# A change to a kernel

A Trainium2 kernel in Tile. Each change is traced through the code before it is run; then its result is given, and at the end why.

## The inputs

From the reference program:

~~~python
D_MODEL = 1024
BATCH = 1
SEQ = 256
DEPTH = 2
GRID_W = 64
CTX_LEN = 256
N_EVEN = (DEPTH + 1) // 2
N_ODD = DEPTH // 2
N_MOD = 9
NORM_EPS = 1e-6
MACARON = 0.5
FFN_HIDDEN = 256 * ((8 * D_MODEL // 3 + 255) // 256)
DA_HEADS = D_MODEL // 128
DA_HEAD_DIM = 64
DA_WIDTH = DA_HEADS * 2 * DA_HEAD_DIM
DA_SUBLN_EPS = 1e-5
Q_BLOCK = 128
ROPE_BASE = 10000.0
SSD_HEAD_DIM = 64
SSD_INNER = D_MODEL
SSD_HEADS = SSD_INNER // SSD_HEAD_DIM
SSD_GROUPS = 2
SSD_STATE = 128
SSD_CONV = 5
SSD_CHUNK = 128
SSD_CONV_DIM = SSD_INNER + 2 * SSD_GROUPS * SSD_STATE
SSD_NORM_EPS = 1e-5
SSD_DT_MIN = 0.001
SSD_DT_MAX = 0.1
EVEN_IN = 3 * DA_WIDTH + SSD_INNER + SSD_CONV_DIM + 2 * SSD_HEADS
EVEN_OUT = DA_WIDTH + SSD_INNER
TM_HEAD = 64
TM_HEADS = D_MODEL // TM_HEAD
TM_DECAY_LORA = 64
TM_AAA_LORA = 64
TM_MV_LORA = 32
TM_GATE_LORA = 160
TM_GN_EPS = 64e-5
kernel_name = 'hybrid_diffattn_ssd_rwkv7_macaron_dit'
_first_inputs = setup_inputs
_narrow_inputs = setup_inputs
~~~

The reference program's inputs, by name, type and shape:

~~~text
x: float32 [1, 256, 1024]
c: float32 [1, 1024]
ctx: float32 [1, 256, 1024]
c_ctx: float32 [1024]
ada_w: float32 [2, 1024, 9216]
ada_b: float32 [2, 9216]
norm_w: float32 [2, 6, 1024]
ffn_w_in: float32 [2, 2, 1024, 5632]
ffn_w_out: float32 [2, 2, 2816, 1024]
ev_w_in: float32 [1, 1024, 5664]
ev_w_out: float32 [1, 2048, 1024]
da_lambda: float32 [1, 4, 64]
da_subln: float32 [1, 128]
ssd_conv_w: float32 [1, 5, 1536]
ssd_conv_b: float32 [1, 1536]
ssd_dt_bias: float32 [1, 2, 16]
ssd_a_log: float32 [1, 2, 16]
ssd_d: float32 [1, 16]
ssd_norm: float32 [1, 1024]
tm_mu: float32 [1, 6, 1024]
tm_w_r: float32 [1, 1024, 1024]
tm_w_k: float32 [1, 1024, 1024]
tm_w_v: float32 [1, 1024, 1024]
tm_w_o: float32 [1, 1024, 1024]
tm_w0: float32 [1, 2, 1024]
tm_w1: float32 [1, 2, 1024, 64]
tm_w2: float32 [1, 2, 64, 1024]
tm_a0: float32 [1, 2, 1024]
tm_a1: float32 [1, 2, 1024, 64]
tm_a2: float32 [1, 2, 64, 1024]
tm_g1: float32 [1, 1024, 160]
tm_g2: float32 [1, 160, 1024]
tm_k_k: float32 [1, 1024]
tm_k_a: float32 [1, 1024]
tm_r_k: float32 [1, 1024]
tm_ln_w: float32 [1, 1024]
tm_ln_b: float32 [1, 1024]
tm_v0: float32 [0, 1024]
tm_v1: float32 [0, 1024, 32]
tm_v2: float32 [0, 32, 1024]
~~~

## The kernel

This version passes the check below. Parts that the changes do not touch are left out, as marked.

~~~python
from contextlib import ExitStack
import math
import numpy as np
import concourse.bass as bass
import concourse.tile as tile
from concourse import mybir
F32 = mybir.dt.float32
F32R = mybir.dt.float32r
AF = mybir.ActivationFunctionType
ALU = mybir.AluOpType
AX = mybir.AxisListType
PSUM = bass.MemoryType.PSUM
D = 1024
T = 512
NF = 2816
NMOD = 9
class Weights:
    def __init__(self, K, ahead_raw, ahead_split):
        self.K, self.items = K, []
        self.n_raw = self.n_split = self.n_used = 0
        self.raw, self.parts = {}, {}
        self.ahead_raw, self.ahead_split = ahead_raw, ahead_split
        self.limit = None
    def add(self, key, src, shape, pool=None):
        self.items.append((key, src, shape, pool))
    def _load(self):
        key, src, shape, pool = self.items[self.n_raw]
        t = self.K.raw.tile([128, shape[0], shape[1]], F32, tag="raw", name="raw")
        if isinstance(src, list):
            n = shape[1] // len(src)
            for j, a in enumerate(src):
# ... lines 32 to 34 left out
        self.raw[self.n_raw] = t
        self.n_raw += 1
    def _split(self):
        K, i = self.K, self.n_split
        key, src, shape, pool = self.items[i]
        raw = self.raw.pop(i)
        p, tag = (K.w, "w") if pool is None else (K.wx, "wx")
        hi = p.tile([128, shape[0], shape[1]], F32R, tag=tag, name="whi")
        lo = p.tile([128, shape[0], shape[1]], F32R, tag=tag, name="wlo")
        K.nc.scalar.copy(out=hi, in_=raw)
        K.nc.vector.tensor_tensor(out=lo, in0=raw, in1=hi.bitcast(F32), op=ALU.subtract)
        self.parts[i] = (hi, lo)
        self.n_split += 1
    def run_ahead(self, n_split=None):
        n = len(self.items) if self.limit is None else self.limit
        want = min(n, self.n_used + (self.ahead_split if n_split is None else n_split))
        while self.n_split < want:
            while self.n_raw <= self.n_split:
                self._load()
            self._split()
        while self.n_raw < min(n, self.n_split + self.ahead_raw):
            self._load()
    def get(self, key, ahead=None):
        assert self.items[self.n_used][0] == key, (self.items[self.n_used][0], key)
        i = self.n_used
        self.n_used += 1
        if self.n_split <= i:
            self.n_used = i
            self.run_ahead(1)
            self.n_used = i + 1
        self.run_ahead(ahead)
        return self.parts.pop(i)
class Kern:
    def __init__(self, ctx, tc, ins, out):
        self.ctx, self.tc, self.nc, self.ins, self.out = ctx, tc, tc.nc, ins, out
        nc = self.nc
        P = lambda name, bufs, **kw: ctx.enter_context(tc.tile_pool(name=name, bufs=bufs, **kw))
# ... lines 72 to 78 stand in the diff
        self.open_stream()
    def open_stream(self):
        from contextlib import ExitStack
        self.stream = ExitStack()
        P = lambda name, bufs: self.stream.enter_context(self.tc.tile_pool(name=name, bufs=bufs, side="right", reuse_waits="tile"))
        self.htp, self.raw, self.w = P("ht", 1), P("raw", 5), P("w", 8)
        self.hth = self.htp.tile([128, 8, T], F32R, name="hth")
        self.htl = self.htp.tile([128, 8, T], F32R, name="htl")
# ... lines 87 to 95 stand in the diff
        elif len(shape) == 3:
            v = v.rearrange("p (a b c) -> p a b c", a=shape[0], b=shape[1])
        return v
    def setup(self):
        nc, i = self.nc, self.ins
        self.ident = self.const.tile([128, 128], F32, name="ident")
        ones = self.const.tile([128, 128], F32, name="ones")
        self.ones = ones
        nc.gpsimd.memset(ones, 1.0)
        nc.gpsimd.affine_select(out=self.ident, in_=ones, pattern=[[-1, 128]], compare_op=ALU.is_equal,
                                fill=0.0, base=0, channel_multiplier=1)
        self.mhalf = self.const.tile([128, 16], F32, name="mhalf")
        nc.gpsimd.memset(self.mhalf, -0.5)
        rows = self.const.tile([16, 128], F32, name="crows")
        nc.sync.dma_start(out=rows[0:8, :], in_=i["c"].rearrange("b (k p) -> (b k) p", p=128))
        nc.sync.dma_start(out=rows[8:16, :], in_=i["c_ctx"].rearrange("(k p) -> k p", p=128))
        cs = self.const.tile([16, 128], F32, name="csilu")
# ... lines 113 to 121 stand in the diff
            nc.sync.dma_start(out=br[0:72, :], in_=i["ada_b"][l].rearrange("(m p) -> m p", p=128))
            nc.sync.dma_start(out=br[72:120, :], in_=i["norm_w"][l].rearrange("s (k p) -> (s k) p", p=128))
            pb = self.bank((120,))
            nc.tensor.transpose(pb, br[0:120, :], self.ident[0:120, 0:120])
            c = self.const.tile([128, 120], F32, name=f"cols{l}")
            nc.vector.tensor_copy(c, pb)
            self.bc.append(c[:, 0:72].rearrange("p (m k) -> p m k", m=9))
            self.nwc.append(c[:, 72:120].rearrange("p (s k) -> p s k", s=6))
    def load_x(self, tt):
        x = self.tmp.tile([128, D], F32, tag="xt", name="xt", bufs=2)
        if self.first:
            src = self.ins["ctx" if tt < 2 else "x"][0, (tt % 2) * 128:(tt % 2) * 128 + 128, :]
        else:
# ... lines 135 to 165 stand in the diff
            w = self.nwc[l][:, 2 * s, :].unsqueeze(2).to_broadcast([128, 8, 2])
            nc.vector.scalar_tensor_tensor(out=o, in0=o, scalar=1.0, in1=w, op0=ALU.add, op1=ALU.mult)
            self.g[l, s] = o
        else:
            w = self.nwc[l][:, 2 * s + 1, :].unsqueeze(2).to_broadcast([128, 8, 2])
# ... lines 171 to 177 stand in the diff
    def ada_gate(self, l, s):
        nc = self.nc
        o = self.gt[l, s]
        t = self.gate_pool.tile([128, 2, D], F32, tag="gate", name="gate", bufs=1)
        for r in range(2):
            for h in range(2):
                ps = self.bank((4, 128))
                for k in range(4):
                    nc.tensor.transpose(ps[:, k, :], o[:, 4 * h + k, r:r + 1].to_broadcast([128, 128]), self.ident)
                nc.scalar.copy(out=t[:, r, 512 * h:512 * h + 512], in_=ps.rearrange("p a b -> p (a b)"))
        self.gate[l, s] = t
    def rstd(self, src, eps, n, junk):
        nc = self.nc
        ss = self.small.tile([128, 1], F32, tag="ss", name="ss")
        nc.scalar.activation(out=junk, in_=src, func=AF.Square, accum_out=ss)
        ms = self.small.tile([128, 1], F32, tag="ms", name="ms")
        nc.gpsimd.tensor_scalar(out=ms, in0=ss, scalar1=1.0 / n, scalar2=eps, op0=ALU.mult, op1=ALU.add)
        r = self.small.tile([128, 1], F32, tag="rstd", name="rstd")
        nc.gpsimd.tensor_tensor(out=r, in0=ms, in1=self.mhalf[:, 0:1], op=ALU.pow)
        return r
    def pre(self, tt, l, s, x):
        nc, r = self.nc, (1 if tt < 2 else 0)
        xn = self.tmp.tile([128, D], F32, tag="xn", name="xn")
        rs = self.rstd(x, 1e-6, D, xn)
        nc.vector.tensor_scalar(out=xn, in0=x, scalar1=rs, scalar2=None, op0=ALU.mult)
        hf = self.tmp.tile([128, 8, 128], F32, tag="hf", name="hf")
        g, sh = self.g[l, s], self.sh[l, s]
        for h in range(2):
            ps = self.bank((4, 128))
            for k in range(4):
                nc.tensor.transpose(ps[:, k, :], xn[:, (4 * h + k) * 128:(4 * h + k + 1) * 128], self.ident)
            for k in range(4):
                kk = 4 * h + k
                nc.vector.tensor_scalar(out=hf[:, kk, :], in0=ps[:, k, :], scalar1=g[:, kk, r:r + 1],
                                        scalar2=sh[:, kk, r:r + 1], op0=ALU.mult, op1=ALU.add)
        c = slice(tt * 128, tt * 128 + 128)
        nc.scalar.copy(out=self.hth[:, :, c], in_=hf)
        nc.vector.tensor_tensor(out=self.htl[:, :, c], in0=hf, in1=self.hth[:, :, c].bitcast(F32), op=ALU.subtract)
    def post(self, tt, l, s, y, x, keep=True):
        nc, r = self.nc, (1 if tt < 2 else 0)
        xn = self.tmp.tile([128, D], F32, tag="xn", name="xn")
        rs = self.rstd(y, 1e-6, D, xn)
        nc.vector.scalar_tensor_tensor(out=y, in0=y, scalar=rs, in1=self.gate[l, s][:, r, :], op0=ALU.mult, op1=ALU.mult)
        nc.vector.tensor_tensor(out=x, in0=x, in1=y, op=ALU.add)
        if keep:
            nc.sync.dma_start(out=self.xres[tt * 128:tt * 128 + 128, :], in_=x)
    def mm3(self, out, wh, wl, xh, xl, start, stop):
        mm = self.nc.tensor.matmul
        mm(out, lhsT=wh, rhs=xh, start=start, stop=False)
# ... lines 227 to 233 stand in the diff
                for u in range(2):
                    for kh in range(2):
# ... lines 236 to 241 stand in the diff
                        self.W.add(("out", l, s, hf, k),
                                   wo[k * 128:k * 128 + 256, hf * 512:hf * 512 + 512].rearrange("(k p) c -> p k c", p=128), (2, 512))
            else:
                for j, k in enumerate(range(m0, m0 + n)):
                    self.W.add(("fin", l, s, k), wo[k * 128:k * 128 + 128, :].rearrange("p (a c) -> p a c", a=2), (2, 512),
                               pool="wx" if j < 2 else None)
    def ffn_in(self, l, s, m, c0, n, gh, gl):
        nc = self.nc
        sg = []
        for u in range(2):
            ws = [self.W.get(("in", l, s, m, u, kh)) for kh in range(2)]
            for q in range(2):
                ps = self.bank((n,))
                for k in range(8):
# ... lines 256 to 261 stand in the diff
                    sg.append(t)
                else:
                    t = sg[q]
                    nc.vector.tensor_tensor(out=t[:, 0:n], in0=t[:, 0:n], in1=ps, op=ALU.mult)
                    a = self.gp.tile([128, T], F32R, tag="g", name="gh")
                    b = self.gp.tile([128, T], F32R, tag="g", name="gl")
                    nc.scalar.copy(out=a[:, 0:n], in_=t[:, 0:n])
                    nc.vector.tensor_tensor(out=b[:, 0:n], in0=t[:, 0:n], in1=a[:, 0:n].bitcast(F32), op=ALU.subtract)
                    gh.append(a)
                    gl.append(b)
    def ffn(self, l, s, tts, epi):
        nc = self.nc
# ... lines 274 to 283 stand in the diff
                    for k in range(0, nk, 2):
                        wh, wl = self.W.get(("out", l, s, hf, m0 + k))
                        for q in range(2):
                            for t in range(len(tts)):
                                ts = slice(t * 128, t * 128 + 128)
                                self.mm3(acc[t], gh[k + q][:, ts], gl[k + q][:, ts], wh[:, q, :], wl[:, q, :],
                                         k + q == 0, k + q == nk - 1)
                    for t in range(len(tts)):
                        ya = self.ya[:, t, hf * 512:hf * 512 + 512]
                        if p == 0:
                            nc.scalar.copy(out=ya, in_=acc[t])
                        else:
                            nc.vector.tensor_tensor(out=ya, in0=ya, in1=acc[t], op=ALU.add)
            else:
                ws = [self.W.get(("fin", l, s, m0 + k), ahead=nk - 1 - k) for k in range(nk)]
                order = list(range(2, nk)) + [0, 1]
                prev = None
                for t, tt in enumerate(tts):
                    ts = slice(t * 128, t * 128 + 128)
                    x = self.load_x(tt)
                    acc = [self.bank() for _ in range(2)]
                    for ks in (order[:-2], order[-2:]):
                        for hf in range(2):
                            for k in ks:
                                self.mm3(acc[hf], gh[k][:, ts], gl[k][:, ts], ws[k][0][:, hf, :], ws[k][1][:, hf, :],
                                         k == order[0], k == order[-1])
                    if prev:
                        self.ffn_end(prev, epi)
                    prev = (t, tt, acc, x)
                self.W.run_ahead(2)
                self.ffn_end(prev, epi)
    def ffn_end(self, prev, epi):
        t, tt, acc, x = prev
        for hf in range(2):
            ya = self.ya[:, t, hf * 512:hf * 512 + 512]
            self.nc.vector.tensor_tensor(out=ya, in0=ya, in1=acc[hf], op=ALU.add)
        epi(tt, self.ya[:, t, :], x)
# ... lines 321 to 333 left out
def plan0(K):
    w, wo = K.ins["ev_w_in"][0], K.ins["ev_w_out"][0]
    add = K.W.add
# ... lines 337 to 352 left out
    for p, ks in enumerate(OUT0):
# ... lines 354 to 361 left out
def proj_fm(K, name, m, evac, n=T, c0=0):
    ws = [K.W.get((name, m, kh)) for kh in range(2)]
    for q in range(2):
        ps = K.bank((n,))
        for k in range(8):
            wh, wl = ws[k // 4]
# ... lines 368 to 370 left out
def mixer0(K, epi, dbg=None):
    tc, nc, ins = K.tc, K.nc, K.ins
    ctx = K.ctx_stack()
    with ctx:
# ... lines 375 to 377 left out
        scr_pool = pool("m0d", 1, space=bass.MemoryType.DRAM)
        xfm = [mp.tile([128, T], F32, name=f"xfm{q}") for q in range(8)]
        rq, rg = None, None
        vctx = K.ctx_stack()
        side = lambda s, name, bufs: tc.tile_pool(name=name, bufs=bufs, side=s, reuse_waits="tile")
        with side("right", "ssd", 1) as sp:
            with side("right", "ssdt", 1) as tp:
                st = ssd(K, c, sp, tp, scr_pool, xfm)
            with side("right", "ssdg", 1) as gp:
                for g in range(2):
                    ssd_group(K, c, gp, g, *st, xfm)
                vtm = vctx.enter_context(side("left", "m0v", 1)).tile([128, 4, D], F32, name="vtm")
# ... lines 390 to 393 left out
        op = ctx.enter_context(side("right", "m0o", 1))
        ofm = [op.tile([128, T], F32, name=f"ofm{h}") for h in range(8)]
        with side("left", "att", 2) as ap:
            rq = attention(K, c, op, ap, vtm, ofm)
        vctx.close()
        with side("left", "gt", 2) as gp:
            rg = ssd_gate(K, c, op, gp, xfm)
# ... lines 401 to 403 left out
        out0(K, c, mp, xfm, ofm, rq, rg, epi)
def consts0(K, mp):
    nc, ins = K.nc, K.ins
    c = {}
    for d, op_mult in enumerate((-1, 1)):
# ... lines 409 to 413 left out
    nc.sync.dma_start(out=rows[0:60, :], in_=ins["ssd_conv_w"][0].rearrange("k (m p) -> (k m) p", p=128))
    nc.sync.dma_start(out=rows[60:72, :], in_=ins["ssd_conv_b"][0].rearrange("(m p) -> m p", p=128))
    nc.sync.dma_start(out=rows[72:80, :], in_=ins["ssd_norm"][0].rearrange("(m p) -> m p", p=128))
    nc.sync.dma_start(out=rows[80:81, :], in_=ins["da_subln"])
    ps = K.bank((81,))
    nc.tensor.transpose(ps, rows[0:81, :], K.ident[0:81, 0:81])
# ... lines 420 to 429 left out
    nc.sync.dma_start(out=db, in_=ins["ssd_d"][0].partition_broadcast(128))
# ... lines 431 to 435 left out
    with nc.allow_non_contiguous_dma(reason="32 values"):
        nc.sync.dma_start(out=dtc[96:128, 0:1], in_=ins["ssd_dt_bias"][0].rearrange("d (h o) -> (d h) o", o=1))
        nc.sync.dma_start(out=dtc[96:128, 1:2], in_=ins["ssd_a_log"][0].rearrange("d (h o) -> (d h) o", o=1))
# ... lines 439 to 452 left out
    nc.vector.tensor_tensor(out=ls[:, 0:1], in0=ls[:, 3:4], in1=ls[:, 2:3], op=ALU.subtract)
# ... lines 454 to 456 left out
    nc.sync.dma_start(out=co, in_=ins["rope_cos"])
    nc.sync.dma_start(out=si, in_=ins["rope_sin"])
# ... lines 459 to 468 left out
def ssd(K, c, sp, tp, scr_pool, xfm):
    tc, nc, ins = K.tc, K.nc, K.ins
    (wh, wl) = K.W.get(("dt",))
    ps = K.bank()
# ... lines 473 to 475 left out
    u = tp.tile([128, 4, T], F32, name="dtw")
# ... lines 477 to 482 left out
    pt = K.bank((4, 2, 32))
    for t in range(4):
        for w in range(2):
            nc.tensor.transpose(pt[:, t, w, :], u[s, 2 + w, t * 128:t * 128 + 128], K.ident[s, s])
    dtm = sp.tile([128, 4, 2, 32], F32, name="dtm")
    nc.vector.tensor_copy(dtm, pt)
    pa = [K.bank((4, 16)) for _ in range(2)]
# ... lines 490 to 498 left out
    nc.vector.tensor_tensor(out=toend, in0=ptot, in1=acs, op=ALU.subtract)
# ... lines 500 to 502 left out
    rows = tp.tile([32, 2, T], F32, name="acsr")
# ... lines 504 to 508 left out
    scr = scr_pool.tile([32, T], F32, name="acscr")
    for d in range(2):
        nc.sync.dma_start(out=scr[d * 16:d * 16 + 16, :], in_=rows[d * 16:d * 16 + 16, d, :])
    bfm = [sp.tile([128, T], F32, name=f"bfm{g}") for g in range(2)]
    cfm = [sp.tile([128, T], F32, name=f"cfm{g}") for g in range(2)]
    btm = sp.tile([128, 2, 4, 128], F32, name="btm")
    xtm = [sp.tile([128, 4, 512], F32, name=f"xtm{g}") for g in range(2)]
    def to_tm(src, dst):
        pt = K.bank((4, 128))
        for t in range(4):
            nc.tensor.transpose(pt[:, t, :], src[:, t * 128:t * 128 + 128], K.ident)
        nc.scalar.copy(out=dst, in_=pt)
    def conv(m, ps):
# ... lines 522 to 524 left out
        nc.scalar.copy(out=xp[:, :, 2:258], in_=ps.rearrange("p (a b) -> p a b", a=2))
# ... lines 526 to 540 left out
def vproj(K, vtm, hf):
    nc = K.nc
    acc = [K.bank() for _ in range(4)]
    for k in range(0, 8, 2):
        wh, wl = K.W.get(("v", hf, k))
        for q in range(2):
            for t in range(4):
                ts = slice(t * 128, t * 128 + 128)
                K.mm3(acc[t], K.hth[:, k + q, ts], K.htl[:, k + q, ts], wh[:, q, :], wl[:, q, :], k + q == 0, k + q == 7)
    for t in range(4):
        nc.scalar.copy(out=vtm[:, t, hf * 512:hf * 512 + 512], in_=acc[t])
def ssd_group(K, c, sp, g, dtm, acs, toend, cdec, scr, bfm, cfm, btm, xtm, xfm):
# ... lines 553 to 555 left out
    for d, seq in ((0, (0, 1, 2, 3)), (1, (1, 0, 3, 2))):
        for n, t in enumerate(seq[:3]):
            cs = slice(d * 16 + g * 8, d * 16 + g * 8 + 8)
            xw = sp.tile([128, 8, 64], F32, tag="xw", name="xw", bufs=2)
            nc.vector.tensor_tensor(out=xw, in0=xtm[:, t, :].rearrange("p (h e) -> p h e", h=8),
                                    in1=toend[:, t, cs].unsqueeze(2).to_broadcast([128, 8, 64]), op=ALU.mult)
# ... lines 562 to 564 left out
            if n == 0:
                nc.scalar.copy(out=h, in_=ps)
            else:
                nc.vector.tensor_tensor(out=h, in0=hs[d, t], in1=cdec[:, t, cs].unsqueeze(2).to_broadcast([128, 8, 64]),
# ... lines 569 to 571 left out
    for t in range(4):
# ... lines 573 to 576 left out
        for d in range(2):
# ... lines 578 to 582 left out
            for h in range(8):
                col = d * 16 + g * 8 + h
                nc.vector.tensor_scalar(out=e[:, h, :], in0=ab[:, h, :], scalar1=acs[:, t, col:col + 1], scalar2=0.0,
                                        op0=ALU.subtract, op1=ALU.min)
# ... lines 587 to 591 left out
            mats.append(e)
            if (d, t) in [k for k in hs]:
# ... lines 594 to 596 left out
                offs.append((f, hs[d, t]))
        for q in range(4):
# ... lines 599 to 601 left out
            for n, term in enumerate(terms):
                for hh in range(2):
                    l, r = term(2 * q + hh)
                    nc.tensor.matmul(py[64 * hh:64 * hh + 64, :], lhsT=l, rhs=r, start=(n == 0), stop=(n == len(terms) - 1))
            f = 4 * g + q
            nc.vector.scalar_tensor_tensor(out=xfm[f][:, ts], in0=xfm[f][:, ts], scalar=c["d"][:, f:f + 1], in1=py,
# ... lines 608 to 614 stand in the diff
            t = ap.tile([128, T], F32, tag=name, name=name, bufs=3)
            if name == "q":
                nc.scalar.activation(out=t, in_=ps, func=AF.Copy, scale=0.125)
            else:
                nc.scalar.copy(out=t, in_=ps)
# ... lines 620 to 626 left out
    def probs(h, qt, nk):
# ... lines 628 to 631 left out
        for m in range(2):
# ... lines 633 to 636 left out
            p = ap.tile([128, T], F32, tag=f"p{m}", name=f"p{m}", bufs=2)
            nc.scalar.activation(out=p[:, 0:nk], in_=ps, func=AF.Exp, bias=mx[:, m:m + 1], accum_out=sm[:, m:m + 1])
            ps_.append(p)
# ... lines 640 to 645 left out
        pt = K.bank((nk // 128, 128))
        for j in range(nk // 128):
            nc.tensor.transpose(pt[:, j, :], p0[:, j * 128:j * 128 + 128], K.ident)
        return pt
    def head(h):
        for lat in range(2):
            nk = 512 if lat else 256
            at = ap.tile([128, 4, 256], F32, tag="at", name="at", bufs=2)
            for j in range(2):
                pt = probs(h, 2 * lat + j, nk)
                nc.scalar.copy(out=at[:, 0:nk // 128, j * 128:j * 128 + 128], in_=pt)
# ... lines 657 to 661 left out
        sq = ap.tile([128, T], F32, tag="sq", name="sq", bufs=2)
        nc.scalar.activation(out=sq, in_=ofm[h], func=AF.Square)
        nc.tensor.matmul(ssp[0:8, :], lhsT=c["ohc"][:, h, :], rhs=sq, start=(h == 0), stop=(h == 7))
# ... lines 665 to 669 left out
    rq = mp.tile([8, T], F32, name="rq")
    rms_rows(K, mp, ssp[0:8, :], rq, 128, 1e-5)
    return rq
def rms_rows(K, mp, ps, out, n, eps):
    nc = K.nc
    e = mp.tile([8, 1], F32, tag="epsr", name="epsr")
    nc.gpsimd.memset(e, eps)
    p = out.shape[0]
    nc.scalar.activation(out=out, in_=ps, func=AF.Sqrt, scale=1.0 / n, bias=e[0:p, :])
# ... lines 679 to 685 stand in the diff
        nc.vector.tensor_tensor(out=xfm[m], in0=xfm[m], in1=sz, op=ALU.mult)
        sq = gp.tile([128, T], F32, tag="sz", name="sq")
        nc.scalar.activation(out=sq, in_=xfm[m], func=AF.Square)
        nc.tensor.matmul(ssp[0:2, :], lhsT=c["ohc"][:, m // 4, 0:2], rhs=sq, start=(m == 0), stop=(m == 7))
    for m in (0, 2, 4, 6):
        proj_fm(K, "z", m, evac)
    rg = mp.tile([2, T], F32, name="rg")
    rms_rows(K, mp, ssp[0:2, :], rg, 512, 1e-5)
    return rg
def out0(K, c, mp, xfm, ofm, rq, rg, epi):
    tc, nc = K.tc, K.nc
    with tc.tile_pool(name="out0", bufs=1, reuse_waits="tile") as op:
        K.tmp = op
        K.gate_pool = op
        K.ya = op.tile([128, 4, D], F32, name="ya")
        K.ada_gate(0, 1)
        hl = {}
        def split(k):
# ... lines 704 to 710 left out
            a = op.tile([128, T], F32R, tag="oh", name="oh", bufs=6)
            b = op.tile([128, T], F32R, tag="ol", name="ol", bufs=6)
            nc.scalar.copy(out=a, in_=src)
            nc.vector.tensor_tensor(out=b, in0=src, in1=a.bitcast(F32), op=ALU.subtract)
            hl[k] = (a, b)
        for p, ks_ in enumerate(OUT0):
            for k in ks_:
                split(k)
            for hf in range(2):
                acc = [K.bank() for _ in range(4)]
                for k in ks_[::2]:
                    wh, wl = K.W.get(("eo", hf, k))
                    for q in range(2):
                        a, b = hl[k + q]
                        for t in range(4):
                            ts = slice(t * 128, t * 128 + 128)
                            K.mm3(acc[t], a[:, ts], b[:, ts], wh[:, q, :], wl[:, q, :], k + q == ks_[0], k + q == ks_[-1])
                for t in range(4):
                    ya = K.ya[:, t, hf * 512:hf * 512 + 512]
                    if p == 0:
                        nc.scalar.copy(out=ya, in_=acc[t])
                    else:
                        nc.vector.tensor_tensor(out=ya, in0=ya, in1=acc[t], op=ALU.add)
        for k in FIN0:
            split(k)
        ws = {k: K.W.get(("ef", k), ahead=FIN0[-1] - k) for k in FIN0}
        prev = None
        for tt in range(4):
            ts = slice(tt * 128, tt * 128 + 128)
            x = K.load_x(tt)
            acc = [K.bank() for _ in range(2)]
            for hf in range(2):
                for k in FIN0:
                    a, b = hl[k]
                    K.mm3(acc[hf], a[:, ts], b[:, ts], ws[k][0][:, hf, :], ws[k][1][:, hf, :], k == FIN0[0], k == FIN0[-1])
            if prev:
                K.ffn_end(prev, epi)
            prev = (tt, tt, acc, x)
        K.W.run_ahead(2)
        K.ffn_end(prev, epi)
# ... lines 751 to 754 left out
    same = (tau // L) == (t // L)
# ... lines 756 to 772 left out
def plan1(K):
    i, add = K.ins, K.W.add
# ... lines 775 to 785 left out
    K.stop1 = len(K.W.items)
def plan1b(K):
    w = K.ins["tm_w_o"][0]
    for k in range(8):
        K.W.add(("wo", k), w[k * 128:k * 128 + 128, :].rearrange("p (a c) -> p a c", a=2), (2, 512))
class Mixer1:
    def __init__(self, K, epi, dbg=None):
        self.K, self.tc, self.nc, self.ins, self.dbg = K, K.tc, K.nc, K.ins, dbg
        side = lambda s, name, bufs=1, **kw: K.tc.tile_pool(name=name, bufs=bufs, side=s, reuse_waits="tile", **kw)
        with K.ctx_stack() as ctx:
            self.mp = ctx.enter_context(side("left", "m1"))
            self.dp = ctx.enter_context(K.tc.tile_pool(name="m1d", bufs=1, space=bass.MemoryType.DRAM))
            self.consts()
            with side("left", "m1a") as self.ap:
                self.project()
            K.close_stream()
            with K.ctx_stack() as c2:
                self.g = c2.enter_context(side("left", "m1g"))
# ... lines 804 to 809 left out
            K.W.limit = None
            K.open_stream()
            with side("left", "m1o") as self.op:
                self.w_o(epi)
    def consts(self):
        nc, mp, i, K = self.nc, self.mp, self.ins, self.K
# ... lines 816 to 826 left out
        for n in ("k_k", "k_a", "r_k", "ln_w", "ln_b"):
            srcs.append((n, i["tm_" + n][0].rearrange("(k p) -> k p", p=128), 8))
        srcs.append(("a0", i["tm_a0"][0].rearrange("e (k p) -> (e k) p", p=128), 16))
# ... lines 830 to 833 left out
        ps = K.bank((104,))
        nc.tensor.transpose(ps, rows, K.ident[0:104, 0:104])
# ... lines 836 to 843 left out
        self.scr = {n: self.dp.tile([D, T if n != "r" else 256], F32, name=f"scr_{n}") for n in "kvr"}
        self.t1 = [mp.tile([128, T], F32, name=f"t1{d}") for d in range(2)]
# ... lines 846 to 849 left out
        self.a1 = mp.tile([128, T], F32, name="a1o")
        self.sg1 = [mp.tile([128, 256], F32, name=f"sg1{j}") for j in range(2)]
        self.rinv = mp.tile([16, T], F32, name="rinv")
        self.oscr = self.dp.tile([D, 256], F32, name="oscr")
    def project(self):
        K, nc, ap = self.K, self.nc, self.ap
# ... lines 856 to 859 left out
        for s in range(2):
            c = slice(s * 256, s * 256 + 256)
            for k in range(8):
# ... lines 863 to 865 left out
                nc.vector.scalar_tensor_tensor(out=xx[:, k, s], in0=xx[:, k, s], scalar=0.5, in1=h, op0=ALU.mult, op1=ALU.subtract)
        second = (ap.tile([128, 8, T], F32R, name="mixh"), ap.tile([128, 8, T], F32R, name="mixl"))
        sets = [second, (K.hth, K.htl)]
        mu = self.col["mu"]
        def mix(j, idx, streams):
            mh, ml = sets[j % 2]
            for s in streams:
                c = slice(s * 256, s * 256 + 256)
                for k in range(8):
# ... lines 875 to 877 left out
                    nc.scalar.copy(out=mh[:, k, c], in_=m)
                    nc.vector.tensor_tensor(out=ml[:, k, c], in0=m, in1=mh[:, k, c].bitcast(F32), op=ALU.subtract)
            return mh, ml
        def proj(name, mh, ml, streams, evac):
            c0, n = streams[0] * 256, 256 * len(streams)
            for m in (0, 2, 4, 6):
                ws = [K.W.get((name, m, kh)) for kh in range(2)]
                for q in range(2):
                    ps = K.bank((n,))
                    for k in range(8):
                        wh, wl = ws[k // 4]
                        K.mm3(ps, wh[:, k % 4, q * 128:q * 128 + 128], wl[:, k % 4, q * 128:q * 128 + 128],
                              mh[:, k, c0:c0 + n], ml[:, k, c0:c0 + n], k == 0, k == 7)
                    evac(m + q, ps, n)
        def single(key, mh, ml, c0, n):
            wh, wl = K.W.get(key)
            ps = K.bank((n,))
# ... lines 895 to 901 stand in the diff
                nc.scalar.copy(out=t[:, 0:n], in_=ps)
                nc.sync.dma_start(out=self.scr[name][m * 128:m * 128 + 128, :], in_=t[:, 0:n])
                if name == "k":
                    sq = ap.tile([128, T], F32, tag="sq", name="sq", bufs=2)
                    nc.scalar.activation(out=sq, in_=t, func=AF.Square, scale=self.col["k_k"][:, m:m + 1])
                    nc.tensor.matmul(ssk[0:16, :], lhsT=self.oh[:, m, :], rhs=sq, start=(m == 0), stop=(m == 7))
# ... lines 908 to 911 left out
        nc.scalar.activation(out=self.rinv, in_=ssk[0:16, :], func=AF.Sqrt)
# ... lines 913 to 919 left out
        ps = single(("w1",), mh, ml, 0, T)
# ... lines 921 to 924 left out
        ps = single(("a1",), mh, ml, 0, T)
        nc.scalar.copy(out=self.a1, in_=ps)
        mh, ml = mix(5, 5, lat)
        ps = single(("g1", 0), mh, ml, 256, 256)
        nc.scalar.activation(out=self.sg1[0], in_=ps, func=AF.Sigmoid)
        ps = single(("g1", 32), mh, ml, 256, 256)
        nc.scalar.activation(out=self.sg1[1][96:128, :], in_=ps[96:128, :], func=AF.Sigmoid)
    def prep(self, fg, lat):
        K, nc, g = self.K, self.nc, self.g
        W = 128 if lat else 64
        tk = slice(256 * lat, 256 * lat + 256)
        self.ST = ST = [g.tile([128, 8, 4, W], F32, tag=f"st{par}", name=f"st{par}") for par in range(2)]
        self.AB = AB = g.tile([128, 32, W], F32, tag="ab", name="ab")
# ... lines 938 to 944 left out
        for d in range(2):
# ... lines 946 to 948 left out
            nc.sync.dma_start(out=w2[64 * d:64 * d + 64, :], in_=self.ins["tm_w2"][0, d][:, fc])
            nc.sync.dma_start(out=w2[o:o + 1, :], in_=self.ins["tm_w0"][0, d:d + 1, fc])
# ... lines 951 to 957 left out
            sig.append(s)
        a2 = g.tile([128, 512], F32, tag="a2", name="a2")
        nc.sync.dma_start(out=a2, in_=self.ins["tm_a2"][0].rearrange("e r d -> (e r) d")[:, fc])
        if lat:
            self.bonus = g.tile([128, 4, 256], F32, tag="bonus", name="bonus")
        for q in range(4):
# ... lines 964 to 980 left out
            for d in range(2):
# ... lines 982 to 985 left out
                for w in range(5):
                    n = 128 if w < 4 else 64
                    out = pv[0][:, w, :] if w < 4 else pv[1][0:64, :]
                    nc.tensor.transpose(out, v[d][:, 64 * w:64 * w + n], K.ident)
                nc.scalar.copy(out=VP[64:128, fd], in_=pv[0][64:128, :, 0:64])
                nc.scalar.copy(out=VP[0:64, fd, 0:3], in_=pv[0][0:64, 1:4, 64:128])
                nc.scalar.copy(out=VP[0:64, fd, 3], in_=pv[1][0:64, 64:128])
# ... lines 993 to 1025 left out
                for par in range(2):
                    p, o = slice(64 * par, 64 * par + 64), slice(64 - 64 * par, 128 - 64 * par)
                    ps = K.bank((4, W))
# ... lines 1029 to 1031 left out
                    nc.scalar.copy(out=AB[p, 4 * fd:4 * fd + 4, :], in_=ps[p])
                    nc.scalar.copy(out=ST[par][o, fd], in_=ps[o])
                    nw = W // 64
                    msk = lambda x, base: nc.gpsimd.affine_select(
                        out=x, in_=x, pattern=[[0, 4], [1, x.shape[2] // 64], [1, 64]], compare_op=ALU.is_ge, fill=0.0,
# ... lines 1037 to 1040 left out
                    pt = K.bank((4, 64))
                    for c in range(4):
                        nc.tensor.transpose(pt[:, c, :], bk[p, c, par:par + 2, :].rearrange("p a t -> p (a t)"), K.ident[p, p])
                    nc.vector.tensor_copy(BT[par][:, fd], pt)
# ... lines 1045 to 1054 left out
        nc.vector.tensor_tensor(out=Lg[:, :, 0, 0:3], in0=Lg[:, :, 0, 0:3], in1=Lg[:, :, 1, 1:4], op=ALU.subtract)
# ... lines 1056 to 1058 left out
    def invert(self):
        K, nc, g = self.K, self.nc, self.g
# ... lines 1061 to 1069 left out
        tmp = g.tile([128, 32, 32], F32, tag="invt", name="invt")
        for j in range(31):
            n, w = 31 - j, j + 1
            t = tmp[:, 0:n, 0:w]
            nc.vector.tensor_tensor(out=t, in0=a[:, j + 1:32, j:j + 1].to_broadcast([128, n, w]),
                                    in1=x[:, j:j + 1, 0:w].to_broadcast([128, n, w]), op=ALU.mult)
            nc.vector.tensor_tensor(out=x[:, j + 1:32, 0:w], in0=x[:, j + 1:32, 0:w], in1=t, op=ALU.subtract)
        self.XT = XT = g.tile([128, 32, 64], F32, tag="xt", name="xt")
# ... lines 1078 to 1086 left out
        for hb in range(2):
# ... lines 1088 to 1093 left out
            for par in range(2):
                r1 = slice(64 * par + 32, 64 * par + 64)
                nc.scalar.copy(out=cp[r1, us, :], in_=ps[r1])
# ... lines 1097 to 1104 left out
    def recur(self, fg, lat):
        K, nc, g = self.K, self.nc, self.g
# ... lines 1107 to 1112 left out
        def new_sv(d, c):
            t = []
            for par in range(2):
# ... lines 1116 to 1118 left out
                t.append(s)
# ... lines 1120 to 1129 left out
        for c in range(4):
            for d in range(2):
# ... lines 1132 to 1138 left out
                nc.scalar.copy(out=z, in_=pz)
# ... lines 1140 to 1145 left out
                for par in range(2):
# ... lines 1147 to 1150 left out
                    uv.append(t)
# ... lines 1152 to 1186 left out
    def output(self, fg):
        K, nc, g = self.K, self.nc, self.g
        y = self.y
        g2 = [g.tile([128, 512], F32, tag=f"g2{j}", name=f"g2{j}") for j in range(2)]
# ... lines 1191 to 1197 stand in the diff
            nc.tensor.matmul(pm, lhsT=self.blk, rhs=y[:, q, :], start=True, stop=True)
            nc.vector.scalar_tensor_tensor(out=y[:, q, :], in0=pm, scalar=-1.0 / 64, in1=y[:, q, :], op0=ALU.mult, op1=ALU.add)
            sq = g.tile([128, 256], F32, tag="eex", name="ysq", bufs=2)
            nc.scalar.activation(out=sq, in_=y[:, q, :], func=AF.Square)
            nc.tensor.matmul(pss[0:16, :], lhsT=self.oh[:, ft, :], rhs=sq, start=(q == 0), stop=(q == 3))
        rr = g.tile([16, 256], F32, tag="rr", name="rr")
        nc.scalar.activation(out=rr, in_=pss[0:16, :], func=AF.Sqrt, scale=1.0 / 64, bias=self.eps[0:16, :])
# ... lines 1205 to 1222 left out
    def w_o(self, epi):
        K, nc, op = self.K, self.nc, self.op
        K.tmp = K.gate_pool = op
        K.ya = op.tile([128, 2, D], F32, name="ya")
        K.ada_gate(1, 1)
        oh, ol = [], []
        for k in range(8):
# ... lines 1230 to 1232 left out
            nc.scalar.copy(out=a, in_=o)
            nc.vector.tensor_tensor(out=b, in0=o, in1=a.bitcast(F32), op=ALU.subtract)
            oh.append(a)
            ol.append(b)
        acc = [[K.bank() for _ in range(2)] for _ in range(2)]
        for k in range(4):
            wh, wl = K.W.get(("wo", k))
            for t in range(2):
                ts = slice(t * 128, t * 128 + 128)
                for hf in range(2):
                    K.mm3(acc[t][hf], oh[k][:, ts], ol[k][:, ts], wh[:, hf, :], wl[:, hf, :], k == 0, k == 3)
        for t in range(2):
            for hf in range(2):
                nc.scalar.copy(out=K.ya[:, t, hf * 512:hf * 512 + 512], in_=acc[t][hf])
        ws = {k: K.W.get(("wo", k), ahead=7 - k) for k in range(4, 8)}
        prev = None
        for t in range(2):
            ts = slice(t * 128, t * 128 + 128)
            x = K.load_x(2 + t)
            acc = [K.bank() for _ in range(2)]
            for hf in range(2):
                for k in range(4, 8):
                    K.mm3(acc[hf], oh[k][:, ts], ol[k][:, ts], ws[k][0][:, hf, :], ws[k][1][:, hf, :], k == 4, k == 7)
            if prev:
                K.ffn_end(prev, epi)
# ... lines 1258 to 1288 stand in the diff
        K.W.limit = K.stop1
        K.setup()
        def step(l, s, l2, s2):
            def epi(tt, y, x):
                K.post(tt, l, s, y, x)
                K.pre(tt, l2, s2, x)
            return epi
        def last(tt, y, x):
# ... lines 1297 to 1306 stand in the diff
_INS = ['x', 'c', 'ctx', 'c_ctx', 'ada_w', 'ada_b', 'norm_w', 'ffn_w_in', 'ffn_w_out', 'ev_w_in', 'ev_w_out', 'da_lambda',
        'da_subln', 'ssd_conv_w', 'ssd_conv_b', 'ssd_dt_bias', 'ssd_a_log', 'ssd_d', 'ssd_norm', 'tm_mu', 'tm_w_r', 'tm_w_k',
        'tm_w_v', 'tm_w_o', 'tm_w0', 'tm_w1', 'tm_w2', 'tm_a0', 'tm_a1', 'tm_a2', 'tm_g1', 'tm_g2', 'tm_k_k', 'tm_k_a',
        'tm_r_k', 'tm_ln_w', 'tm_ln_b']
_OUT = ((1, 256, 1024), 'float32')
def kernel(**inputs):
# ... lines 1313 to 1315 left out
    arrays, ins = {}, {}
    consts = dict(zip(("rope_cos", "rope_sin"), rope_tables()), wkv_consts=consts_wkv(), wkv_sel=sel_wkv())
    for name in _INS + list(consts):
        a = np.ascontiguousarray(consts[name] if name in consts else inputs[name])
        arrays[f"in_{name}_dram"] = a
        ins[name] = nc.dram_tensor(f"in_{name}_dram", a.shape, mybir.dt.from_np(a.dtype), kind="ExternalInput").ap()
    out = nc.dram_tensor("out_0_dram", _OUT[0], mybir.dt.from_np(np.dtype(_OUT[1])), kind="ExternalOutput").ap()
    with tile.TileContext(nc) as tc:
        model(tc, nc, ins, out)
    r = run_bass_kernel_spmd(nc, [arrays], core_ids=[0])
    return r.results[0]["out_0_dram"]
~~~

## The check

Each version is built for the chip and then run in the instruction-level simulator with its race detector on. The run must end, and the outputs must be finite and agree with the reference within bounds. A version can fail by a data race, a semaphore race, a deadlock, NaN or inf, wrong values, a read of memory that it has not written, or a refusal by the build. The simulator fills memory that was never written with NaN and refuses most reads of bytes that still belong to an earlier tile. Tile gives a tile its slot at its first write; tiles of one tag take their slots in the order in which the code first writes them, while other ready work may be reordered; a deadlock over slots is found when the kernel is built.

## Change 1, to the kernel above

~~~diff
--- before.py
+++ after.py
@@ -72,7 +72,8 @@
         self.const = P("const", 1)
         self.small = P("small", 6)
         self.raw = self.w = None
-        self.ps = P("ps", 8, space=PSUM)
+        self.ps = P("ps", 6, space=PSUM)
+        self.acc = P("acc", 2, space=PSUM)
         self.xres = ctx.enter_context(tc.tile_pool(name="xres", bufs=1, space=bass.MemoryType.DRAM)).tile([T, D], F32, name="xres")
         self.first = True
         self.W = Weights(self, 4, 4)
@@ -87,9 +88,9 @@
     def close_stream(self):
         assert self.W.n_raw == self.W.n_used
         self.stream.close()
-    def bank(self, shape=(512,), name="ps"):
+    def bank(self, shape=(512,), name="ps", long=False):
         n = int(np.prod(shape))
-        t = self.ps.tile([128, 512], F32, tag="b", name=name)
+        t = (self.acc if long else self.ps).tile([128, 512], F32, tag="b", name=name)
         v = t[:, 0:n]
         if len(shape) == 2:
             v = v.rearrange("p (a b) -> p a b", a=shape[0])
@@ -113,9 +114,15 @@
         nc.scalar.activation(out=cs, in_=rows, func=AF.Silu)
         ps = self.bank((16,))
         nc.tensor.transpose(ps, cs, self.ident[0:16, 0:16])
-        self.cs = self.const.tile([128, 8, 32], F32, name="cs")
-        nc.gpsimd.memset(self.cs, 0.0)
-        nc.vector.tensor_copy(self.cs[:, :, 0:2].rearrange("p k r -> p r k"), ps.rearrange("p (r k) -> p r k", r=2))
+        csf = self.const.tile([128, 8, 4], F32, name="csf")
+        self.cs = self.const.tile([128, 8, 128], F32R, name="cs")
+        z = self.raw.tile([128, 8, 128], F32, tag="raw", name="csz")
+        nc.gpsimd.memset(z, 0.0)
+        nc.vector.tensor_copy(csf[:, :, 0:2].rearrange("p k r -> p r k"), ps.rearrange("p (r k) -> p r k", r=2))
+        nc.vector.tensor_copy(z[:, :, 0:2], csf[:, :, 0:2])
+        nc.scalar.copy(out=self.cs, in_=z)
+        nc.vector.tensor_tensor(out=csf[:, :, 2:4], in0=csf[:, :, 0:2], in1=self.cs[:, :, 0:2].bitcast(F32), op=ALU.subtract)
+        nc.scalar.copy(out=self.cs[:, :, 2:4], in_=csf[:, :, 2:4])
         self.bc, self.nwc = [], []
         for l in range(2):
             br = self.small.tile([128, 128], F32, tag="brow", name="brow", bufs=1)
@@ -135,31 +142,36 @@
             src = self.xres[tt * 128:tt * 128 + 128, :]
         self.nc.sync.dma_start(out=x, in_=src)
         return x
-    def ada_raw(self, l, m):
+    def ada_plan(self, l, m, k):
+        self.W.add(("ada", l, m, k), self.ins["ada_w"][l, k * 128:(k + 1) * 128, m * D:(m + 1) * D]
+                   .rearrange("p (a c) -> p a c", a=2), (2, 512))
+    def ada_chunk(self, l, m, k):
+        if k == 0:
+            self.ada_ps = [self.bank(long=True) for _ in range(2)]
+        ws = self.W.get(("ada", l, m, k))
+        for w in range(2):
+            for h in range(2):
+                self.nc.tensor.matmul(self.ada_ps[h], lhsT=self.cs[:, k, :], rhs=ws[w][:, h, :],
+                                      start=(k == 0 and w == 0), stop=(k == 7 and w == 1))
+        if k == 7:
+            self.ada_mod(l, m)
+    def ada_raw(self):
         nc = self.nc
-        ps = self.bank((256,))
+        r = self.tmp.tile([4, 1024], F32, tag="adar", name="adar")
+        for h in range(2):
+            nc.scalar.copy(out=r[:, 512 * h:512 * h + 512], in_=self.ada_ps[h][0:4, :])
+        pt = self.bank((8, 4))
         for k in range(8):
-            a = self.ada.tile([128, 1024], F32, tag="ada", name="ada")
-            nc.sync.dma_start(out=a, in_=self.ins["ada_w"][l, k * 128:(k + 1) * 128, m * D:(m + 1) * D])
-            for j in range(4):
-                nc.tensor.matmul(ps[32 * j:32 * j + 32, :], lhsT=self.cs[:, k, :], rhs=a[:, 256 * j:256 * j + 256],
-                                 start=(k == 0), stop=(k == 7))
-        r = self.small.tile([128, 256], F32, tag="adar", name="adar", bufs=2)
-        nc.scalar.copy(out=r, in_=ps)
-        pt = self.bank((2, 128))
-        for h in range(2):
-            nc.tensor.transpose(pt[:, h, :], r[:, 128 * h:128 * h + 128], self.ident)
-        c = self.small.tile([128, 8, 2], F32, tag="adac", name="adac", bufs=2)
-        nc.vector.tensor_copy(c.rearrange("p (j h) r -> p h j r", h=2),
-                              pt.rearrange("p h (j q) -> p h j q", q=32)[:, :, :, 0:2])
-        return c
+            nc.tensor.transpose(pt[:, k, :], r[:, 128 * k:128 * k + 128], self.ident[0:4, 0:4])
+        return pt
     def ada_mod(self, l, m):
         nc = self.nc
         s, kind = divmod(m, 3)
-        c = self.ada_raw(l, m)
+        c = self.ada_raw()
         b = self.bc[l][:, m, :].unsqueeze(2).to_broadcast([128, 8, 2])
-        o = self.small.tile([128, 8, 2], F32, tag=f"mod{kind}", name=f"mod{kind}", bufs=3)
-        nc.vector.tensor_tensor(out=o, in0=c, in1=b, op=ALU.add)
+        o = self.small.tile([128, 8, 2], F32, tag=f"mod{kind}", name=f"mod{kind}", bufs=6)
+        nc.vector.tensor_tensor(out=o, in0=c[:, :, 0:2], in1=b, op=ALU.add)
+        nc.vector.tensor_tensor(out=o, in0=o, in1=c[:, :, 2:4], op=ALU.add)
         if kind == 0:
             self.sh[l, s] = o
         elif kind == 1:
@@ -171,7 +183,7 @@
             nc.vector.scalar_tensor_tensor(out=o, in0=o, scalar=1.0 if s == 1 else 0.5, in1=w,
                                            op0=ALU.mult, op1=ALU.mult)
             self.gt[l, s] = o
-    sh, g, gt, gate = {}, {}, {}, {}
+    sh, g, gt, gate, slots = {}, {}, {}, {}, {}
     def ctx_stack(self):
         from contextlib import ExitStack
         return ExitStack()
@@ -227,7 +239,13 @@
         mm(out, lhsT=wh, rhs=xl, start=False, stop=False)
         mm(out, lhsT=wl, rhs=xh, start=False, stop=stop)
     PARTS = ((0, 8), (8, 8), (16, 6))
-    def ffn_plan(self, l, s):
+    def ffn_plan(self, l, s, mods=()):
+        chunks = [(*m, k) for m in mods for k in range(8)]
+        slots = [[] for _ in range(44)]
+        for i, ch in enumerate(chunks):
+            slots[i * 44 // len(chunks)].append(ch)
+        self.slots[l, s] = slots
+        slots = iter(slots)
         wi, wo = self.ins["ffn_w_in"][l, s // 2], self.ins["ffn_w_out"][l, s // 2]
         for p, (m0, n) in enumerate(self.PARTS):
             for m in range(m0, m0 + n, 2):
@@ -236,6 +254,9 @@
                         c0 = u * NF + m * 128
                         self.W.add(("in", l, s, m, u, kh),
                                    wi[kh * 512:kh * 512 + 512, c0:c0 + 256].rearrange("(k p) c -> p k c", p=128), (4, 256))
+                    for _ in range(2):
+                        for ch in next(slots):
+                            self.ada_plan(*ch)
             if p < 2:
                 for hf in range(2):
                     for k in range(m0, m0 + n, 2):
@@ -256,6 +277,8 @@
                     wh, wl = ws[k // 4]
                     self.mm3(ps, wh[:, k % 4, q * 128:q * 128 + 128], wl[:, k % 4, q * 128:q * 128 + 128],
                              self.hth[:, k, c0:c0 + n], self.htl[:, k, c0:c0 + n], k == 0, k == 7)
+                for ch in self.slots[l, s].pop(0):
+                    self.ada_chunk(*ch)
                 if u == 0:
                     t = self.tmp.tile([128, T], F32, tag="sg", name="sg", bufs=3)
                     nc.scalar.activation(out=t[:, 0:n], in_=ps, func=AF.Silu)
@@ -274,10 +297,10 @@
         c0, n = tts[0] * 128, len(tts) * 128
         for p, (m0, nk) in enumerate(self.PARTS):
             gh, gl = [], []
+            if p == 2:
+                self.ada_gate(l, s)
             for m in range(m0, m0 + nk, 2):
                 self.ffn_in(l, s, m, c0, n, gh, gl)
-                if self.todo:
-                    self.ada_mod(*self.todo.pop(0))
             if p < 2:
                 for hf in range(2):
                     acc = [self.bank() for _ in tts]
@@ -608,7 +631,7 @@
                                            op0=ALU.mult, op1=ALU.add)
 def attention(K, c, mp, ap, vtm, ofm):
     nc = K.nc
-    ssp = K.bank((T,), name="attss")
+    ssp = K.bank((T,), name="attss", long=True)
     qk = {}
     def rope(name):
         def evac(m, ps):
@@ -679,7 +702,7 @@
     nc.vector.reciprocal(out=out, in_=out)
 def ssd_gate(K, c, mp, gp, xfm):
     nc = K.nc
-    ssp = K.bank((T,), name="ssdss")
+    ssp = K.bank((T,), name="ssdss", long=True)
     def evac(m, ps):
         sz = gp.tile([128, T], F32, tag="sz", name="sz")
         nc.scalar.activation(out=sz, in_=ps, func=AF.Silu)
@@ -895,7 +918,7 @@
             for k in range(8):
                 K.mm3(ps, wh[:, k, :], wl[:, k, :], mh[:, k, c0:c0 + n], ml[:, k, c0:c0 + n], k == 0, k == 7)
             return ps
-        ssk = K.bank((T,), name="ssk")
+        ssk = K.bank((T,), name="ssk", long=True)
         def store(name):
             def evac(m, ps, n):
                 t = ap.tile([128, T], F32, tag="st", name="st", bufs=3)
@@ -1191,7 +1214,7 @@
         fc = slice(fg * 512, fg * 512 + 512)
         nc.sync.dma_start(out=g2[0], in_=self.ins["tm_g2"][0, 0:128, fc])
         nc.sync.dma_start(out=g2[1][96:128, :], in_=self.ins["tm_g2"][0, 128:160, fc])
-        pss = K.bank((256,), name="gnss")
+        pss = K.bank((256,), name="gnss", long=True)
         for q in range(4):
             ft = 4 * fg + q
             pm = K.bank((256,))
@@ -1258,31 +1281,29 @@
             prev = (t, 2 + t, acc, x)
         K.W.run_ahead(2)
         K.ffn_end(prev, epi)
-def run_ffn(K, l, s, tts, epi, mods=()):
-    mods = list(mods)
+def run_ffn(K, l, s, tts, epi):
     side = lambda name, bufs: K.tc.tile_pool(name=name, bufs=bufs, side="left", reuse_waits="tile")
-    with side("tmp", 1) as K.tmp, side("gp", 16) as K.gp, side("wx", 4) as K.wx, side("ada", 2) as K.ada:
+    with side("tmp", 1) as K.tmp, side("gp", 16) as K.gp, side("wx", 4) as K.wx:
         K.gate_pool = K.tmp
         K.ya = K.tmp.tile([128, len(tts), D], F32, name="ya")
         if K.first:
             for m in range(2):
-                K.ada_mod(0, m)
+                for k in range(8):
+                    K.ada_chunk(0, m, k)
             for tt in range(4):
                 K.pre(tt, 0, 0, K.load_x(tt))
-            K.W.run_ahead()
-            K.ada_mod(0, 2)
-        K.ada_gate(l, s)
-        K.todo = mods
         K.ffn(l, s, tts, epi)
         K.first = False
-        assert not K.todo
 def model(tc, nc, ins, out):
     with ExitStack() as ctx:
         K = Kern(ctx, tc, ins, out)
-        K.ffn_plan(0, 0)
+        for m in range(2):
+            for k in range(8):
+                K.ada_plan(0, m, k)
+        K.ffn_plan(0, 0, [(0, m) for m in range(2, 8)])
         plan0(K)
-        K.ffn_plan(0, 2)
-        K.ffn_plan(1, 0)
+        K.ffn_plan(0, 2, [(0, 8)] + [(1, m) for m in range(4)])
+        K.ffn_plan(1, 0, [(1, m) for m in range(4, 9)])
         plan1(K)
         plan1b(K)
         K.ffn_plan(1, 2)
@@ -1297,10 +1318,10 @@
             K.post(tt, 1, 2, y, x, keep=False)
             nc.sync.dma_start(out=out[0, (tt - 2) * 128:(tt - 1) * 128, :], in_=x)
         every, lat = [0, 1, 2, 3], [2, 3]
-        run_ffn(K, 0, 0, every, step(0, 0, 0, 1), [(0, m) for m in (3, 4, 5, 6, 7, 8)])
+        run_ffn(K, 0, 0, every, step(0, 0, 0, 1))
         mixer0(K, step(0, 1, 0, 2))
-        run_ffn(K, 0, 2, every, step(0, 2, 1, 0), [(1, m) for m in (0, 1, 2, 3, 4)])
-        run_ffn(K, 1, 0, every, step(1, 0, 1, 1), [(1, m) for m in (5, 6, 7, 8)])
+        run_ffn(K, 0, 2, every, step(0, 2, 1, 0))
+        run_ffn(K, 1, 0, every, step(1, 0, 1, 1))
         Mixer1(K, step(1, 1, 1, 2))
         run_ffn(K, 1, 2, lat, last)
         K.stream.close()
~~~

### Trace

1. The diff in order.
 - `ps` goes from 8 to 6 banks, a pool `acc` takes 2, and `bank` gains `long`.
 - `cs` becomes [128,8,128] F32R, built through `csf` and through `z` in tag `raw`.
 - `ada_plan` and `ada_chunk` stream the modulation weights through `W`. `ada_raw` copies 4 rows into `adar` and transposes them into a bank of shape (8,4). The mod tags get 6 buffers.
 - `ffn_plan` spreads chunks over 44 slots and `ffn_in` pops one slot per `q`. `ada_gate` moves to `p == 2`.
 - `attss`, `ssdss`, `ssk` and `gnss` use `acc`. `run_ffn` loses pool `ada` and its `mods`, and `model` plans the mods.

2. Are the bytes of `cs` all written? `z` is memset on GpSimd over 8x128, then its columns 0:2 come from `csf`. `nc.scalar.copy(out=self.cs, in_=z)` writes all of `cs`. The subtraction fills `csf[:, :, 2:4]` after `csf[:, :, 0:2]` is present, and the last copy puts it in `cs` columns 2:4. Columns 4:128 are zero. No column is read before it is written, and both writes of `cs` have an F32R output.

3. Is `z` dangerous in tag `raw`? It takes 8*128*4 = 4096 bytes, the same as a [128,4,256] raw tile. Setup runs before any printed `get`, so it is the first of the tag. Its last reader is the copy to `cs`, which needs no weight. The slot is freed with nothing later required.

4. Arithmetic of one chunk. lhsT is `cs[:, k, :]`, [128,128], and rhs is `ws[w][:, h, :]`, [128,512], both F32R. The output is [128,512] F32, 2048 bytes, exactly one bank. Rows 0:2 collect hi*(whi+wlo) and rows 2:4 collect lo*(whi+wlo). `start` holds only at k=0, w=0 and `stop` at k=7, w=1. Could the two groups clear each other? The Trainium skill's page on PSUM says that a first matmul clears the written bits of its whole bank. Each `h` has its own `acc` tile, and so its own bank. The sums survive.

5. `ada_raw`: `r` is [4,1024], and both halves are written by ScalarE from `ada_ps[h][0:4, :]`. The transpose of `r[:, 128*k : 128*k+128]` takes a [4,128] input and identity [4,4] to [128,4] at `pt[:, k, :]`. Feature k*128+p thus lands at partition p, column k, which matches `bc` with its "p (m k)" layout. `ada_mod` adds `c[:, :, 0:2]` and the bias, then `c[:, :, 2:4]`. Each VectorE add has one PSUM input, so the limit of one tensor input from PSUM is kept. Values agree with c·W + b.

6. Do plan and use meet in the same order? PARTS gives 4+4+3 = 11 steps of m, times u=2, times q=2, which is 44 slots. The plan adds kh 0, kh 1, slot, slot for each u. `ffn_in` gets kh 0 and kh 1, then pops after q=0 and after q=1. `iter(slots)` does not empty the stored list. With 48 chunks, i*44//48 gives slot 0 both i=0 and i=1, and the last, i=47, gives 43. With 40 chunks the last is 39*44//40 = 42. With empty `mods` the division is never evaluated. The assert in `get` holds, and every chunk is consumed inside its own FFN.

7. Do weight slots lock? Tag `w` has 8 tiles, four items. For the first u of FFN (0,0): A, B, then chunks C and C' after q=0, then D after q=1. A and B are live through q=1. At C' the live items are A, B, C, C', exactly four. D needs C's slot or A's. C frees once its matmuls end, and A after q=1, which precedes D's matmuls in program order. A doubled second slot gives A, B, C, D, D', and D' again follows A's last read. The split emitted ahead waits for earlier matmuls only. No cycle arises here.

8. The start: 16 ada items are consumed before `pre`. After the sixteenth `get`, splitting has reached item 20 and loading item 24. Four split items fit the 8 tiles once the ada items are released, and four raws fit the 5 slots. `load_x` therefore depends on no slot held by the FFN weights. At the end, `fin` uses `wx` for j<2 and `w` for four items. The last ada `get` splits at most four fin items, two into each pool. `close_stream` compares `n_raw` with `n_used`, and `stop1` is the list length after plan1, so the added items are counted in it.

9. Is any modulation read too early?
 - FFN (0,0): mod 2 ends at slot 7*44//48 = 6, before the gate at p=2. Mods 3 and 4 serve `pre(0,1)`, 5 the gate in `out0`, and 6 and 7 `pre(0,2)`.
 - FFN (0,2): mod 8 ends at slot 7. Mods (1,0) and (1,1) serve its epilogue and (1,2) the next gate.
 - FFN (1,0): (1,3) is done already and (1,4) comes first. Mods 5 to 8 are ready for later use.
 - Each kind has six (l,s) tiles and 6 buffers, so none has to wait for another's slot.

10. The `acc` pool: the next mod's k=0 takes the two banks after ScalarE has copied the previous ones to `r`, which needs only earlier work. An `ada_ps` may stay open across the `out` phase, which takes four banks of `ps`. No mod is open when a mixer starts, so `attss`, `ssdss`, `ssk` and `gnss` each find a free bank.

11. Six banks elsewhere. `out` and `vproj` take 4. In the last part of an FFN, two accumulators plus two of `prev` make 4, leaving 2 for the transposes of `pre`. `w_o` takes 4, which its copies free before the last pair is needed. `prep` shows `pv` as two, then `ps` and `pt`. Attention shows short lives. The banks held in `recur` and part of `invert` stand in lines left out, so their peak cannot be counted.

12. Space: `cs` grows by 3072 bytes, `csf` adds 128, the mod tags add 9*64 = 576, and the old `adar` and `adac` give back 2176. That is 1600 bytes net throughout. In the FFN, pool `ada` returns 8192 against 4096 for the new `adar`, so the FFN shrinks. The mixer total cannot be formed.

13. Weighing. The riskiest visible access is the split of a doubled chunk while A and B are held. It closes because exactly four items are live and C is consumed before D. The ada accumulation is isolated by `self.acc`. What remains open is a bank peak above six in the unprinted recurrence, or 1600 bytes in a mixer, neither of them shown by a printed line. The forecast is that the check is passed.

Verdict before the run: it passes the check (chance of passing: 79 in 100).

### Result

The version passed the check.

## Why change 1 passed

A near version deadlocked:

~~~text
DeadlockException: Deadlock detected!
Tile xt_3249 (needed by I-3250, InstDMACopy from kernel.py::142) is waiting for a slot of tag 'xt' (without tag= or offset=, a tile's tag is its name) of pool 'tmp' (bufs=2); all of that tag's slots are held by xt_3128, xt_3168.
Tile whi_757 (needed by I-759, InstTensorCopy from kernel.py::44) is waiting for a slot of tag 'w' of pool 'w' (bufs=8); all of that tag's slots are held by whi_665, whi_671, whi_739, whi_751, wlo_666, wlo_672, wlo_740, wlo_752.
[cut]
~~~

From that version to this one (the hunks that bear on the fault; 7 others are left out):

~~~diff
--- before.py
+++ after.py
@@ -157,5 +158,5 @@
     def ada_raw(self):
         nc = self.nc
-        r = self.raw.tile([128, 1024], F32, tag="raw", name="adar")[0:4, :]
+        r = self.tmp.tile([4, 1024], F32, tag="adar", name="adar")
         for h in range(2):
             nc.scalar.copy(out=r[:, 512 * h:512 * h + 512], in_=self.ada_ps[h][0:4, :])
~~~

The easiest place to break is `ada_raw`, which runs inside `ffn_in` while two weight items are still needed for `q=1`. The line that keeps it right is `r = self.tmp.tile([4, 1024], F32, tag="adar", name="adar")`.

The near version took `r` from tag `raw`, behind weight loads already written in the code. With A and B held, the ada item i at k=7 comes next. Its `get` emits splits through i+4 and loads through i+8. Placing those loads and then `r` in five `raw` slots needs the split of i+4. That needs four item slots in `w`, so A and B must be released.

They are read again by `q=1`, whose `ps` follows `pt` in tag `b`, and `pt` waits for `r`. First writes of one tag keep code order, so the loop closes. This order rule is the checker's stated one; the cycle comes from the code.

Mod (0,2) reaches k=7 in slot 6, after a `q=0`. The message fits: `whi_665` and `whi_671` are likely A and B, `whi_739` and `whi_751` the next two items, and `whi_757` waits. The `xt` wait is likely downstream.

In `tmp`, `r` waits for no load. The move to `acc` is not needed to explain this message; it was not run separately.

On a chip. No chip run of this version is shown, and a pass in the simulator leaves that open.

The trace in hindsight. The forecast was right. One sentence is false: step 7's claim that the split emitted ahead "waits for earlier matmuls only". By the `get` of ada item i, after `q=0`, the splits of i+3 and i+4 have been emitted, and these wait for A and B, which the `q=1` matmuls, written later in the code, still read.

Step 10 came nearest to the deciding point: copying to `r` "needs only earlier work". Step 7 closed the `w` slots with that false sentence; its conclusion that no cycle arises holds here, because nothing that `q=1` needs waits for those splits. Neither step named the tag of `adar`, nor the chain through `pt` and the next `ps`, so the protecting line was priced in step 12 but not explained. The riskiest access named in step 13, the doubled chunk, was not the one the near run exposed.

Steps 11 and 12 left bank peaks in `recur` and part of `invert`, and the mixer's space, to lines left out. The pass settles both for the build: six banks and the net 1600 bytes fit. It also settles the order of plan and use.

To carry over. When a scratch tile is taken in the middle of a prefetched weight stream, list the loads ahead of it in its tag, and check whether freeing their slots needs work whose own PSUM tile comes later in its tag than one that depends on the scratch tile.
